# A change to a kernel

A Trainium2 kernel in Tile. Each change is traced through the code before it is run; then its result is given, and at the end why.

## The inputs

From the reference program:

~~~python
D_MODEL = 1024
BATCH = 1
SEQ = 512
DEPTH = 2
GRID_W = 64
CTX_LEN = 256
HEAD_DIM = 64
ATTN_W = D_MODEL // 2
N_Q_HEADS = ATTN_W // HEAD_DIM
N_KV_HEADS = max(1, N_Q_HEADS // 4)
GQA_GROUP = N_Q_HEADS // N_KV_HEADS
KV_W = N_KV_HEADS * HEAD_DIM
ROPE_AXIS_DIM = HEAD_DIM // 2
ROPE_THETA = 10000.0
Q_BLOCK = 128
FOURIER_W = D_MODEL // 4
FOURIER_GROUPS = 4
FOURIER_GROUP_DIM = FOURIER_W // FOURIER_GROUPS
HYENA_W = D_MODEL - ATTN_W - FOURIER_W
HYENA_BANDS = 16
HYENA_EMB = 1 + 2 * HYENA_BANDS
HYENA_FILTER_W = 64
HYENA_FAST_DECAY = 0.3
HYENA_SLOW_DECAY = 1.5
HYENA_TARGET = 1e-2
MIX_W = ATTN_W + FOURIER_W + HYENA_W
Q0 = 0
K0 = ATTN_W
V0 = K0 + KV_W
F0 = V0 + KV_W
H0 = F0 + FOURIER_W
IN_W = H0 + 3 * HYENA_W
D_FF = int(math.ceil(8 * D_MODEL / 3 / 128)) * 128
NORM_EPS = 1e-6
DEPTH_2 = 1
N_HEADS_DIL = D_MODEL // (2 * HEAD_DIM)
N_HEADS_NA = D_MODEL // (2 * HEAD_DIM)
WIDTH_DIL = N_HEADS_DIL * HEAD_DIM
WIDTH_NA = N_HEADS_NA * HEAD_DIM
NA_Q_ROWS = 4
def setup_inputs(seed=0):
    out = dict(first_inputs(seed))
    for name, value in second_inputs(seed + 1).items():
        if name != "x":
            out[name + "_2"] = value
    return out
def setup_inputs(seed=0):
    import zlib
    import numpy as np
    out = dict(_drawn_inputs(seed))
    spreads = {}
    factors = {'g_q': 8.0,
     'g_k': 8.0,
     'b_hy_conv': 7.871,
     'hy_b1': 2.955,
     'hy_fr1': 8.0,
     'hy_b2': 3.051,
     'hy_fr2': 8.0,
     'b_ffn_conv': 2.693,
     'g_out_dil_2': 3.976,
     'g_out_na_2': 4.962,
     'norm_ffn_g_2': 3.495,
     'b_group_2': 8.0,
     'b_router_2': 8.0,
     'norm_final_g_2': 2.915}
    for name, (base, spread) in spreads.items():
        noise = np.random.default_rng([zlib.crc32(name.encode()), seed]).standard_normal(out[name].shape)
        drawn = base * np.exp(spread * noise) if base else spread * noise
        out[name] = jnp.asarray(drawn.astype(out[name].dtype))
    for name, factor in factors.items():
        out[name] = (out[name] * factor).astype(out[name].dtype)
    return out
~~~

## The kernel

This version passes the check below. Parts that the changes do not touch are left out, as marked.

~~~python
import math
from collections import deque
from contextlib import contextmanager
import numpy as np
import concourse.bass as bass
import concourse.tile as tile
from concourse import mybir
F32 = mybir.dt.float32
F32R = mybir.dt.float32r
I32 = mybir.dt.int32
BF16 = mybir.dt.bfloat16
AF = mybir.ActivationFunctionType
# ... lines 13 to 33 left out
def consts():
# ... lines 35 to 87 left out
    rp = np.stack([cos, sin], 0).astype(f).reshape(2, 4, 128, 64)
# ... lines 89 to 114 left out
    def add(s, name, a):
        a = np.asarray(a)
        if a.shape[0] < 128:
            a = np.concatenate([a, np.zeros((128 - a.shape[0],) + a.shape[1:], a.dtype)], 0)
        s.off[name] = (s.n, a.shape[1])
        s.parts.append(a)
        s.n += a.shape[1]
# ... lines 122 to 126 left out
    I = {k: np.asarray(v) for k, v in I.items()}
# ... lines 128 to 201 left out
class FM:
    def __init__(s, K, nb, c=True, name="f"):
# ... lines 204 to 217 left out
    def part(s, p, kb, g):
        return s.xb(p, kb) if g == "x" else s.cb(p, kb)
# ... lines 220 to 225 left out
class Kern:
    def __init__(K, tc, A, off, out, dbg=None):
        K.tc, K.nc, K.A, K.off, K.out = tc, tc.nc, A, off, out
        K.dbg = dbg or {}
        K.n = 0
        K.bal = 0.0
        K.gate = None
        K.marks = []
    def pg(K, shape, dt, name):
        return K.pp.tile(shape, dt, tag="pg", name=name)
    def bank(K, shape, dt=F32, name="ps", tag="b"):
        return K.ps.tile(shape, dt, tag=tag, name=name, bufs=K.PS[tag])
    @contextmanager
    def psum(K, **tags):
        with K.tc.tile_pool(name="ps", bufs=1, space=PSUM, reuse_waits="tile") as K.ps:
            K.PS = tags
            yield
    def sm(K, shape, name, dt=F32, bufs=4):
        return K.sp.tile(shape, dt, tag=name, name=name, bufs=bufs)
    def t2(K, shape, name, dt=F32):
        return K.sq.tile(shape, dt, tag="t2", name=name, bufs=K.B_t2)
    def te(K, shape, name, dt=F32):
        return K.sq.tile(shape, dt, tag="te", name=name, bufs=K.B_te)
    def v(K, name, a=0, b=None):
# ... lines 250 to 260 left out
        K.lastmm = mm(out, st[1], mv[0], start=False, stop=stop)
    def wload(K, src, pg=None, off=None, pool=False):
        nc = K.nc
        raw = K.wp.tile([128, 1024], F32, tag="raw", name="raw", bufs=K.NRAW)
# ... lines 265 to 274 left out
        (nc.gpsimd if pool else nc.vector).tensor_tensor(lo, raw, hi.bitcast(F32), op=ALU.subtract)
# ... lines 276 to 279 left out
    def split(K, hi, lo, src, eng=None):
        nc = K.nc
        nc.scalar.activation(hi, src, AF.Copy)
        (eng or nc.vector).tensor_tensor(lo, src, hi.bitcast(F32), op=ALU.subtract)
    def rsqrt(K, v, n, mul, add, name="rs", bufs=4):
        nc = K.nc
        s = K.sm([128, n], name + "s", bufs=bufs)
        nc.vector.tensor_scalar(s, v, mul, add, op0=ALU.mult, op1=ALU.add)
# ... lines 288 to 290 left out
    def setup(K):
        nc, A = K.nc, K.A
        nv = A["cv"].shape[1]
        K.cv = K.cp.tile([128, nv], F32, name="cv")
        nc.sync.dma_start(K.cv, A["cv"])
        K.ident = K.cp.tile([128, 128], F32, name="ident")
        nc.sync.dma_start(K.ident, A["ident"])
        K.identr = K.cp.tile([128, 128], F32R, name="identr")
        nc.vector.tensor_copy(K.identr, K.ident)
        K.nf = 0
        K.sgn = K.cp.tile([128, 19], F32, name="sgn")
        nc.sync.dma_start(K.sgn, A["sgn"])
        K.alt = K.cp.tile([128, 4, 4], F32R, name="alt")
        nc.vector.tensor_copy(K.alt.rearrange("p a b -> p (a b)"), K.sgn[:, 0:16])
        K.hyrn = [[None, None], [None, None]]
        K.hyk = [[None, None], [None, None]]
        K.hyq = [[None, None], [None, None]]
        K.cs = K.cp.tile([128, 8, 32], F32, name="cs")
# ... lines 309 to 311 left out
        K.mhalf = K.cp.tile([128, 16], F32, name="mhalf")
        nc.vector.memset(K.mhalf, -0.5)
        K.md = [[K.dp.tile([2, 1024], F32, name=f"md{i}{g}") if g in (2, 5) else None for g in range(6)] for i in range(2)]
        K.mc = [[None if g in (2, 5) else K.cp.tile([128, 8, 2], F32, name=f"mc{i}{g}") for g in range(6)] for i in range(2)]
        K.xd = K.dp.tile([768, 1024], F32, name="xd")
    def setup3(K):
        K.rope = K.cp.tile([128, 2, 4, 64], F32, name="rope")
# ... lines 319 to 323 left out
    def mod(K, i, groups, ahead=False, tag="m"):
# ... lines 325 to 362 left out
        K.nc.scalar.activation(junk, src, AF.Square, accum_out=ss)
    def to_h(K, xs, tb0, h, cols, dst=None):
# ... lines 365 to 369 left out
        xn = []
# ... lines 371 to 376 left out
        A, B = cols
# ... lines 378 to 400 left out
    def gated(K, ins, gate=None):
# ... lines 402 to 406 left out
    def ldr(K, shape, name, src, pg=None):
# ... lines 408 to 412 left out
    def tt(K, out, a, b, op):
        K.bal += K.share
        if K.bal >= 1.0:
            K.bal -= 1.0
            K.nc.gpsimd.tensor_tensor(out, a, b, op=op)
        else:
            K.nc.vector.tensor_tensor(out, a, b, op=op)
    def butterfly(K, X, sg, names, pg=None):
        A, B = X
        pg = pg or K.pg
        Va = pg([128, 2, 2, 256], F32, names + "a")
        Vb = pg([128, 2, 2, 256], F32, names + "b")
        add, sub = ALU.add, ALU.subtract
# ... lines 426 to 433 left out
    def sums(K, P, names, pg=None):
# ... lines 435 to 446 left out
        nc.vector.tensor_scalar(a, ps, b, fr, op0=ALU.add, op1=ALU.mult)
# ... lines 448 to 457 left out
    def whi(K, shape, dt, name):
        return K.wp.tile(shape, dt, tag="whi", name=name, bufs=K.NW)
    def wlo(K, shape, dt, name):
        return K.wp.tile(shape, dt, tag="wlo", name=name, bufs=K.NW)
# ... lines 462 to 502 left out
    def filter(K, i, g, h2, w3, dec, hf):
# ... lines 504 to 541 left out
        ae = K.te([128, 512], "altr")[:nb]
        nc.scalar.activation(ae, alt, AF.Copy)
        fin = K.bank([128, 24], name="fin")
# ... lines 545 to 554 left out
        K.hyrn[i][g] = rn
# ... lines 556 to 559 left out
        K.hyq[i][g] = e
# ... lines 561 to 567 left out
        if nb == 4:
            V = K.butterfly(K.sums(Fs, "ksum", K.whi), 1, "kv", K.whi)
        else:
# ... lines 571 to 573 left out
            V = [t]
        kd = K.dp.tile([len(V), 128, 1024], F32, name=f"hyk{i}{g}")
        K.hyk[i][g] = kd
# ... lines 577 to 581 left out
        nc.scalar.activation(dst, ps, AF.Identity, scale=w[1], bias=w[3])
        nc.vector.scalar_tensor_tensor(dst[:, 1:n], ps[:, 0:n - 1], w[0], dst[:, 1:n], op0=ALU.mult, op1=ALU.add)
        nc.vector.scalar_tensor_tensor(dst[:, 0:n - 1], ps[:, 1:n], w[2], dst[:, 0:n - 1], op0=ALU.mult, op1=ALU.add)
    def fm_prod(K, h, w, g, tag="b"):
        n = 512 if g == "x" else 256
        ps = K.bank([128, n], name="fps", tag=tag)
# ... lines 588 to 590 left out
    def mixer_in(K, i, pair, h, last):
# ... lines 592 to 626 left out
        for tb in range(6):
# ... lines 628 to 632 left out
            nc.scalar.activation(kr[tb // 4][:, tb % 4].rearrange("p h d -> p (h d)"), ps[:, 0:128], AF.Copy)
            V = q.V[0][:, tb] if tb < 4 else q.V[1][:, tb - 4]
            pv = ps[:, 128:256].rearrange("p (h d) -> p h d", d=64)
            if last:
                nc.scalar.activation(V, pv, AF.Copy)
            else:
              nc.scalar.activation(V[:, :, 0], pv, AF.Copy)
              nc.vector.tensor_tensor(V[:, :, 1], pv, V[:, :, 0].bitcast(F32), op=ALU.subtract)
# ... lines 641 to 644 left out
        K.fd = K.dp.tile([6, 128, 1024], F32, name=f"fd{i}")
        for b in range(2):
            w = K.wk(K.wload(A["win"][i, 6 + b]), 128)
            for g in gs:
# ... lines 649 to 651 left out
                K.split(hi, lo, ps)
                for p, t in enumerate((hi, lo)):
# ... lines 654 to 676 left out
        K.gate = K.lastmm
        return q
    def rot(K, z, x, tv, shape):
# ... lines 680 to 682 left out
        T, H = shape
        for hf in range(2):
            for a in range(2):
                if T == 1:
                    K.nc.gpsimd.tensor_tensor(zv[:, 0, :, a, hf], xv[:, 0, :, a, 1 - hf],
                                              tv[:, :, a, hf].to_broadcast([128, H, 16]), op=ALU.mult)
                else:
                    K.nc.gpsimd.tensor_tensor(zv[:, :, :, a, hf], xv[:, :, :, a, 1 - hf],
                                              tv[:, :, a, hf].unsqueeze(2).to_broadcast([128, T, H, 16]), op=ALU.mult)
    def q_steps(K, i, q, ps, tb, T1, T2):
# ... lines 693 to 698 left out
        def s1():
            nc.scalar.activation(x2.rearrange("p a b -> p (a b)"), ps, AF.Copy)
            nc.scalar.activation(y2.rearrange("p a b -> p (a b)"), ps, AF.Square)
            nc.vector.tensor_reduce(ss, y2, axis=AX.X, op=ALU.add)
            st["r"] = K.rsqrt(ss, 8, 1.0, 64 * EPS, "qr", bufs=2)
        def s2():
            if tb < 4:
                z = K.t2([128, 1, 8, 64], "qz")
                K.rot(z, x, T2[:, 0, tb:tb + 1], (1, 8))
                nc.vector.tensor_tensor(y2, x2, T1[:, 0, tb].unsqueeze(1).to_broadcast([128, 8, 64]), op=ALU.mult)
                nc.vector.tensor_tensor(y2, y2, z[:, 0], op=ALU.add)
            else:
                nc.vector.tensor_tensor(y2, x2, K.v(f"gq{i}").unsqueeze(1).to_broadcast([128, 8, 64]), op=ALU.mult)
            nc.vector.tensor_tensor(y2, y2, st["r"].unsqueeze(2).to_broadcast([128, 8, 64]), op=ALU.mult)
        def s3():
            c0 = (tb % 4) * 128
            for hq in range(2):
                t = K.t2([128, 4, 2, 64], "qt", F32R)
                yv = y2[:, 4 * hq:4 * hq + 4]
                nc.scalar.activation(t[:, :, 0], yv, AF.Copy)
                nc.vector.tensor_tensor(t[:, :, 1], yv, t[:, :, 0].bitcast(F32), op=ALU.subtract)
# ... lines 720 to 722 left out
                if tb < 4:
                    for b in range(2):
                        K.ev(q.Qx[2 * hq + b][:, :, c0:c0 + 128], pt[:, 2 * b:2 * b + 2].bitcast(F32))
                else:
                    K.ev(q.Qc[hq][:, :, c0:c0 + 128], pt.bitcast(F32))
        return [s1, s2, s3]
    def k_steps(K, i, q, x, c, T1, T2):
        nc = K.nc
        T = 2 if c else 4
# ... lines 732 to 735 left out
        def s1():
            nc.scalar.activation(y, x, AF.Square)
            nc.vector.tensor_reduce(ss, y, axis=AX.X, op=ALU.add)
            st["r"] = K.rsqrt(ss.rearrange("p t h -> p (t h)"), 2 * T, 1.0 / 64, EPS, "kr", bufs=2).rearrange("p (t h) -> p t h", h=2)
        def s2():
            if not c:
                z = K.t2([128, 4, 2, 64], "kz")
                K.rot(z, x, T2[:, 1], (4, 2))
                nc.vector.tensor_tensor(y, x, T1[:, 1].unsqueeze(2).to_broadcast([128, 4, 2, 64]), op=ALU.mult)
                nc.vector.tensor_tensor(y, y, z, op=ALU.add)
            else:
                g = K.v(f"gk{i}")
                nc.vector.tensor_tensor(y.rearrange("p t h d -> p (t h) d"), x.rearrange("p t h d -> p (t h) d"),
                                        g.unsqueeze(1).to_broadcast([128, 2 * T, 64]), op=ALU.mult)
            nc.vector.tensor_tensor(y, y, st["r"].unsqueeze(3).to_broadcast([128, T, 2, 64]), op=ALU.mult)
        def s3(tb):
            t = K.t2([128, 2, 2, 2, 64], "kt", F32R)
            yv = y[:, tb].unsqueeze(2).to_broadcast([128, 2, 2, 64])
            nc.scalar.activation(t[:, 0], yv, AF.Copy)
            nc.vector.tensor_tensor(t[:, 1], yv, t[:, 0].bitcast(F32), op=ALU.subtract)
# ... lines 756 to 759 left out
            for a in range(2):
                dst = ((q.KHc, q.KLc) if c else (q.KHx, q.KLx))[a]
                K.ev(dst[:, :, tb * 128:tb * 128 + 128], pt[:, 2 * a:2 * a + 2].bitcast(F32))
# ... lines 763 to 782 left out
    def ev(K, dst, src):
        K.n += 1
        if K.n % 2:
            K.nc.scalar.activation(dst, src, AF.Copy)
        else:
            K.nc.vector.tensor_copy(dst, src)
    def attn_unit(K, q, main, extra, vmain, vextra, dst, f32=False):
# ... lines 790 to 793 left out
        for j in range(2):
            n, kh, kl, bias, _ = main[j]
            s = K.bank([128, 512], name="sps", tag="S")[:, :n]
# ... lines 797 to 799 left out
            if bias is None:
                nc.vector.tensor_reduce(mx[:, 0, j:j + 1], s, axis=AX.X, op=ALU.max, negate=True)
            else:
                nc.vector.tensor_tensor_reduce(out=e, in0=s, in1=bias, scale=-1.0, scalar=1e38, op0=ALU.add, op1=ALU.min,
                                               accum_out=mx[:, 0, j:j + 1])
                s = e
            E.append(e)
            sp.append(s)
        nm = mx[:, 0]
        if extra:
            sx = K.bank([128, 2, 256], name="sxps", tag="S")
            ex = K.te([128, 2, 256], "Ex")
# ... lines 812 to 814 left out
            nc.vector.tensor_reduce(mx[:, 1], sx, axis=AX.X, op=ALU.max, negate=True)
            nm = K.sm([128, 2], "nm")
            nc.vector.tensor_tensor(nm, mx[:, 0], mx[:, 1], op=ALU.min)
        sm = K.sm([128, 2, 2], "smx")
        for j in range(2):
            nc.scalar.activation(E[j], sp[j], AF.Exp, bias=nm[:, j:j + 1], scale=1.0 if main[j][3] is None else -1.0,
                                 accum_out=sm[:, 0, j:j + 1])
        if extra:
            for j in range(2):
                nc.scalar.activation(ex[:, j], sx[:, j], AF.Exp, bias=nm[:, j:j + 1], accum_out=sm[:, 1, j:j + 1])
            nc.vector.tensor_tensor(sm[:, 0], sm[:, 0], sm[:, 1], op=ALU.add)
        rr = K.sm([128, 2], "rr")
        nc.vector.reciprocal(rr, sm[:, 0])
        nb = len(vmain)
# ... lines 829 to 835 stand in the diff
                for t, e, n in ((p[:, 0:4], E[j], 4), (p[:, 4:6], ex[:, j], 2)):
                    pt = K.bank([128, 4, 128], name="ptp", tag="T")[:, :n]
                    for b in range(n):
                        nc.tensor.transpose(pt[:, b], e[:, b * 128:b * 128 + 128], K.ident)
                    K.ev(t, pt)
                for b in range(6):
                    K.mark = nc.tensor.matmul(po[64 * j:64 * j + 64], vmain[b] if b < 4 else vextra[b - 4], p[:, b], start=b == 0, stop=b == 5, tile_position=(0, 64 * j))
            dst(po, None)
            return
        hi = K.pg([128, 4, 256], F32R, "pth")
        lo = K.pg([128, 4, 256], F32R, "ptl")
        for j in range(2):
# ... lines 848 to 850 left out
            nc.gpsimd.tensor_tensor(E[j], E[j], rr[:, j:j + 1].to_broadcast([128, n]), op=ALU.mult)
            pt = K.bank([128, 4, 128], name="ptp", tag="T")
            for b in range(nj):
                nc.tensor.transpose(pt[:, b], E[j][:, b * 128:b * 128 + 128], K.ident)
            c = slice(j * 128, j * 128 + 128)
            K.split(hi[:, o:o + nj, c], lo[:, o:o + nj, c], pt[:, :nj])
        if extra:
            for j in range(2):
                nc.gpsimd.tensor_tensor(ex[:, j], ex[:, j], rr[:, j:j + 1].to_broadcast([128, 256]), op=ALU.mult)
            pt = K.bank([128, 2, 2, 128], name="ptx", tag="T")
            for j in range(2):
                for b in range(2):
                    nc.tensor.transpose(pt[:, b, j], ex[:, j, b * 128:b * 128 + 128], K.ident)
            xl = K.pg([128, 2, 2, 256], F32R, "ptx")
            v = pt.rearrange("p b j c -> p b (j c)")
            K.split(xl[:, 0], xl[:, 1], v)
        po = K.bank([128, 256], name="po", tag="o")
        mm = []
        for b in range(nb):
            js = [j for j in range(2) if main[j][4] <= b < main[j][4] + main[j][0] // 128]
            c = slice(js[0] * 128, js[-1] * 128 + 128)
            for t in (hi, lo):
                mm.append((po[:, c], vmain[b], t[:, b, c], len(js)))
        if extra:
            for b in range(2):
                for p in range(2):
                    mm.append((po, vextra[b], xl[:, p, b], 2))
        mm.sort(key=lambda t: -t[3])
        for j, (o, v, t, _) in enumerate(mm):
            K.mark = nc.tensor.matmul(o, v, t, start=(j == 0), stop=(j == len(mm) - 1))
        t = K.t2([64, 256], "pvl")
        nc.scalar.activation(t, po[64:128], AF.Copy)
# ... lines 883 to 890 left out
    def attention(K, i, q, mixA, last):
        nc = K.nc
        V = [[[t[:, b, kvh] if last else t[:, b, kvh].rearrange("p a b -> p (a b)") for b in range(n)] for t, n in zip(q.V, (4, 2))]
             for kvh in range(2)]
        def out(hi, lo):
            def dst(a, b):
                if b is None:
                    K.split(hi, lo, a)
                    return
                f = K.t2([128, 128], "pvf")
                for hh in range(2):
                    c = slice(hh * 128, hh * 128 + 128)
                    nc.vector.tensor_tensor(f[64 * hh:64 * hh + 64], a[:, c], b[:, c], op=ALU.add)
                K.split(hi, lo, f)
            return dst
        for qb in range(4 if last else 6):
            for hp in range(4):
# ... lines 908 to 910 left out
                c = slice(qb % 4 * 128, qb % 4 * 128 + 128)
# ... lines 912 to 918 left out
    def fourier(K, i, out, last, pg, t2):
# ... lines 920 to 923 left out
        wf = t2([128, 2, 256], "wf")
        nc.sync.dma_start(wf.rearrange("p a b -> p (a b)"), A["wfour"][i])
        wr = pg([128, 2, 2, 256], F32R, "wr")
        K.split(wr[:, 0], wr[:, 1], wf)
        tf = [[K.ldr([128, 2, 384], f"tf{p}{j}", A["ftab"][2 * p + j], pg) for j in range(2)] for p in range(2)]
        W = pg([128, 2, 512], F32R, "Wh"), pg([128, 2, 512], F32R, "Wl")
        for b in range(2):
# ... lines 931 to 934 left out
            K.split(W[0][:, b], W[1][:, b], ps)
        yield
        for g in (["x"] if last else ["x", "c"]):
            nb = 4 if g == "x" else 2
            ab = []
            for r in range(nb):
                if r % 2 == 0:
                    tl = [pg([128, 2, 512], F32R, f"ab{z}") for z in range(2)]
                ps = K.bank([128, 512], name="abps")
                for b in range(2):
                    st = tuple((Fx[z][:, b] if g == "x" else Fc[:, z, b])[:, r:r + nb * 127 + 1:nb] for z in range(2))
                    K.mm3(ps, st, (W[0][:, b], W[1][:, b]), b == 0, b == 1)
                K.split(tl[0][:, r % 2], tl[1][:, r % 2], ps)
                ab.append((tl[0][:, r % 2], tl[1][:, r % 2]))
                if r % 2:
                    yield
            for ob in range(2):
# ... lines 952 to 964 left out
                y = t2([128, 512], "foy")
                if g == "x":
                    e = t2([128, 2, 256], "foe")
                    nc.scalar.activation(e[:, 0, 0:128], P[2][:, 0:128], AF.Copy)
                    nc.scalar.activation(e[:, 1], P[3], AF.Copy)
                    ac = t2([128, 2, 256], "foac")
                    nc.vector.tensor_tensor(ac[:, 0, 0:128], P[0][:, 0:128], e[:, 0, 0:128], op=ALU.add)
                    nc.vector.tensor_tensor(ac[:, 0, 128:256], P[0][:, 0:128], e[:, 0, 0:128], op=ALU.subtract)
                    nc.vector.tensor_tensor(ac[:, 1, 0:128], P[1][:, 0:128], e[:, 1, 0:128], op=ALU.add)
                    nc.vector.tensor_tensor(ac[:, 1, 128:256], P[1][:, 128:256], e[:, 1, 128:256], op=ALU.subtract)
                    nc.gpsimd.tensor_tensor(y[:, 0:256], ac[:, 0], ac[:, 1], op=ALU.add)
                    nc.vector.tensor_tensor(y[:, 256:512], ac[:, 0], ac[:, 1], op=ALU.subtract)
                else:
                    m = 2.0 ** 0.5
                    y = y[:, 0:256]
                    e = t2([128, 128], "foe")
                    nc.scalar.activation(e, P[0][:, 0:128], AF.Copy, scale=m)
                    nc.vector.scalar_tensor_tensor(y[:, 0:128], P[1][:, 0:128], m, e, op0=ALU.mult, op1=ALU.add)
                    nc.vector.scalar_tensor_tensor(y[:, 128:256], P[1][:, 0:128], -m, e, op0=ALU.mult, op1=ALU.add)
                K.split(out.part(0, ob, g), out.part(1, ob, g), y)
                yield
    def hyena(K, i, out, last, pg, t2):
# ... lines 987 to 989 left out
        for gi, g in enumerate(["x"] if last else ["x", "c"]):
# ... lines 991 to 1002 left out
            for j in range(nb // 2):
                t = pg([128, 2, 2, 256], F32, f"kt{j}")
                K.gated(nc.sync.dma_start(t.rearrange("p a b c -> p (a b c)"), K.hyk[i][gi][j]))
                kt.append(t)
            ut = [pg([128, 4, 256], F32R, f"ut{z}") for z in range(2)]
            for r in range(nb):
                ps = K.bank([128, 256], name="utp")
                for cb in range(2):
                    nc.tensor.transpose(ps[:, cb * 128:cb * 128 + 128], u[:, cb, r:r + nb * 127 + 1:nb], K.ident)
                K.split(ut[0][:, r], ut[1][:, r], ps)
# ... lines 1013 to 1015 left out
            for j in range(nb // 2):
                t = pg([128, 2, 2, 256], F32, f"us{j}")
                e = t2([128, 2, 256], "hue")
                for r in (j, j + nb // 2):
# ... lines 1020 to 1023 left out
                    if r == j:
                        nc.scalar.activation(e, ps, AF.Copy)
                nc.vector.tensor_tensor(t[:, 0], e, ps, op=ALU.add)
                nc.vector.tensor_tensor(t[:, 1], e, ps, op=ALU.subtract)
                Sm.append(t)
                yield
            V = K.butterfly(Sm, 1, "uv", pg) if nb == 4 else Sm
            yield
            for v, k in zip(V, kt):
                m = pg([128, 2, 2, 256], F32, "um")
                for j in range(2):
                    K.tt(m[:, j], v[:, j], k[:, j, 1].unsqueeze(1).to_broadcast([128, 2, 256]), ALU.mult)
                    K.tt(v[:, j], v[:, j], k[:, j, 0].unsqueeze(1).to_broadcast([128, 2, 256]), ALU.mult)
                    K.tt(v[:, j, 0], v[:, j, 0], m[:, j, 1], ALU.subtract)
                    K.tt(v[:, j, 1], v[:, j, 1], m[:, j, 0], ALU.add)
                    yield
            if nb == 4:
                Z = [V[0][:, 0], V[0][:, 1], V[1][:, 0], V[1][:, 1]]
# ... lines 1042 to 1094 left out
    def down(K, y, tbs, items, first, tag="b"):
        nc = K.nc
        n = len(items)
        for tb in tbs:
# ... lines 1099 to 1113 left out
        xs = {}
        for tb in tbs:
# ... lines 1116 to 1118 left out
    def pair(K, i, w, p, y, xs, h, G, cols, last=False):
        nc = K.nc
        tb = (2 * p, 2 * p + 1)
# ... lines 1122 to 1135 left out
        K.to_h([xs[t] for t in tb], tb[0], h, cols, ys)
# ... lines 1137 to 1186 left out
        K.gate = K.lastmm
# ... lines 1188 to 1195 left out
        K.share = 0.5 if last else 0.3
# ... lines 1197 to 1201 left out
            return tc.tile_pool(name="wp", bufs=1)
# ... lines 1203 to 1240 left out
                                K.ya = K.wp.tile([128, 1024], F32, tag="raw", name="ya", bufs=K.NRAW)
# ... lines 1242 to 1267 left out
                    return fx.tile(shape, dt, tag="ft", name=name, bufs=4)
# ... lines 1269 to 1306 left out
        K.xs = K.xload(tbs, i == 0)
        K.G = K.grows(i, 0, i == 1)
        K.down(y, tbs, [((lambda tb, b=b: (mixF if b < 2 else mixH).st(b % 2, tb)), ws[b]) for b in range(4)], False)
    def second(K, h):
        nc, A = K.nc, K.A
        y, xs, G = K.y, K.xs, K.G
        K.mf = [K.pg([128, 2, 512], F32, f"mf{b}") for b in range(4)]
        K.acc = [K.t2([128, 512], f"acc{b}") for b in range(2)]
        mix = FM(K, 8, False, "mix2")
        with K.psum(S=3, T=2, o=1, b=2):
            K.phase("win2")
            wv = [K.wk(K.wload(A["win2"][8 + j], K.px), 512) for j in range(4)]
            V = []
            for p in range(2):
                K.pair(1, 1, p, y, xs, h, G, (K.v("gm2"), None), True)
                for kb in (2 * p, 2 * p + 1):
# ... lines 1323 to 1325 left out
                    V.append(K.vsplit(ps))
# ... lines 1327 to 1332 left out
            for n in range(8):
# ... lines 1334 to 1340 left out
                if n == 7:
                    K.w2raw = []
                    for k in range(4):
                        t = K.pg([128, 1024], F32, "w2raw")
                        nc.sync.dma_start(t, A["wout2"][4 + k])
                        K.w2raw.append(t)
# ... lines 1347 to 1361 left out
                if n == 3:
                    V = []
                    for kb in range(4):
                        ps = K.bank([128, 512], name="vps")
                        for j in range(4):
                            nc.tensor.transpose(ps[:, j * 128:j * 128 + 128], vf[j][:, kb * 128:kb * 128 + 128], K.ident)
                        V.append(K.vsplit(ps))
# ... lines 1369 to 1371 left out
        ps = K.bank([128, 4], name="oss")
        for tb in range(4):
            K.nc.tensor.matmul(ps[:, tb:tb + 1], K.acc[br][:, tb * 128:tb * 128 + 128], K.sgn[:, 16:17], start=True, stop=True)
        return K.rsqrt(ps, 4, 1.0 / 512, EPS, "or")
    def out2(K, x, mix, k0, tb, ws, r):
        n = len(ws)
        for hf in range(2):
            c = slice(hf * 512, hf * 512 + 512)
# ... lines 1380 to 1383 left out
    def vsplit(K, ps):
        t = K.pg([128, 8, 2, 64], F32R, "v2")
        pv = ps.rearrange("p (h d) -> p h d", d=64)
        K.split(t[:, :, 0], t[:, :, 1], pv)
# ... lines 1388 to 1394 left out
    def vna(K, j, h, vf):
        w = K.wk(K.wload(K.A["win2"][20 + j]), 128)
        ps = K.fm_prod(h, w, "x")
# ... lines 1398 to 1400 left out
        K.nc.scalar.activation(K.loc(t), K.perm(ps), AF.Copy)
        vf.append(t)
    def mix_split(K, mix, b):
# ... lines 1404 to 1406 left out
        K.nc.scalar.activation(hi, f, AF.Copy, scale=gain)
        K.nc.vector.scalar_tensor_tensor(lo, f, gain, hi.bitcast(F32), op0=ALU.mult, op1=ALU.subtract)
    def head_steps(K, n, h, T):
        nc, A = K.nc, K.A
        br, hp = divmod(n, 4)
        T[n] = [None] * 4
        def qk(s):
# ... lines 1414 to 1416 left out
            lo = K.px([128, 2, 512], F32R, "s2l") if s else K.t2([128, 512], "qlo", F32R)
            for hh in range(2):
                r, o = slice(64 * hh, 64 * hh + 64), slice(64 - 64 * hh, 128 - 64 * hh)
# ... lines 1420 to 1423 left out
                nc.scalar.activation(hv, src, AF.Copy, scale=sc)
                nc.vector.scalar_tensor_tensor(lv, src, sc, hv.bitcast(F32), op0=ALU.mult, op1=ALU.subtract)
# ... lines 1426 to 1433 left out
        def bias():
            bt = []
            for hh in range(2):
                b = K.pg([128, 896], F32, "b2")
                if br == 0:
                    sl = 2.0 ** (-8.0 * (2 * hp + hh + 1) / 8.0)
                    nc.vector.scalar_tensor_tensor(b, K.dt[0], sl, K.dt[1], op0=ALU.mult, op1=ALU.add)
                else:
                    K.gated(nc.sync.dma_start(b, A["rpb"][2 * hp + hh]))
                bt.append(b)
            T[n][3] = bt
        return [lambda: qk(0), lambda: qk(1), bias]
    def heads(K, n, T, V, side):
# ... lines 1447 to 1451 left out
        for qp in range(2):
# ... lines 1453 to 1456 left out
            for hh in range(2):
                main = []
                k0 = 0
                for j in range(2):
# ... lines 1461 to 1466 left out
                    main.append((m, KH[:, hh, kb * 128:kb * 128 + m], KL[:, hh, kb * 128:kb * 128 + m], bt[hh][:, o:o + m], kb - k0))
                nb = 4 if br == 0 else 3
                vst = [V[k0 + b][:, 2 * hp + hh].rearrange("p a b -> p (a b)") for b in range(nb)]
                def dst(a, b, hh=hh):
                    r = slice(64 * hh, 64 * hh + 64)
# ... lines 1472 to 1478 left out
            else:
                sq = K.t2([128, 256], "pvs")
                nc.gpsimd.tensor_tensor(locv(sq), f, f, op=ALU.mult)
                nc.gpsimd.tensor_tensor(tokv(acc), tokv(acc), locv(sq), op=ALU.add)
    def second_tail(K, mix, xs):
        nc, A = K.nc, K.A
        mo = K.pg([128, 512], F32, "moec")
        nc.sync.dma_start(mo, A["moec"])
        wr = K.pg([128, 8, 20], F32, "wrt")
        nc.sync.dma_start(wr.rearrange("p k n -> p (k n)"), A["wrt"])
        nc.gpsimd.tensor_tensor(wr, wr, K.v("gf2").unsqueeze(2).to_broadcast([128, 8, 20]), op=ALU.mult)
        K.eqm = K.rp.tile([128, 256], BF16, name="eqm")
        nc.scalar.activation(K.eqm, mo[:, 128:384], AF.Copy)
        lg = K.rp.tile([128, 4, 20], F32, name="rlg")
# ... lines 1493 to 1499 stand in the diff
        ro = K.branch_norm(1)
        K.wstream(5)
        for tb in range(4):
            K.out2(xs[tb], mix, 4, tb, ws, ro[:, tb:tb + 1])
# ... lines 1504 to 1523 stand in the diff
            if tb < 3:
                nc.gpsimd.tensor_tensor(xs[tb], xs[tb], G, op=ALU.mult)
                nc.scalar.activation(xs[tb], xs[tb], AF.Copy, scale=r)
            else:
                nc.vector.scalar_tensor_tensor(xs[tb], xs[tb], r, G, op0=ALU.mult, op1=ALU.mult)
            nc.sync.dma_start(K.out[tb * 128:tb * 128 + 128, :], xs[tb])
    def route_in(K, x, tb, gf, xnd, wr, lt, lg):
        nc = K.nc
        xt = K.pg([128, 8, 128], F32, "xt")
        for h in range(2):
            ps = K.bank([128, 4, 128], name="rxt", tag="T")
            for k in range(4):
                nc.tensor.transpose(ps[:, k], x[:, (4 * h + k) * 128:(4 * h + k) * 128 + 128], K.ident)
            K.ev(xt[:, 4 * h:4 * h + 4], ps)
        for k in range(8):
            nc.tensor.matmul(lt[:, tb], xt[:, k], wr[:, k], start=(k == 0), stop=(k == 7))
        ss = K.sm([128, 1], "mss")
        K.sumsq(x, ss)
        r = K.rsqrt(ss, 1, 1.0 / D, EPS, "mr")
        nc.vector.scalar_tensor_tensor(lg[:, tb], lt[:, tb], r, K.v("bgr"), op0=ALU.mult, op1=ALU.add)
# ... lines 1544 to 1550 stand in the diff
        red = nc.vector.tensor_reduce
        def sm(shape, name, dt=F32):
            return K.rp.tile([128] + shape, dt, name=name)
        io, e16, r15, tok, dsc, wc = mo[:, 0:128], mo[:, 384:400], mo[:, 400:416], mo[:, 416:420], mo[:, 420:424], mo[:, 424:466]
        dv = dsc.unsqueeze(1).to_broadcast([128, 4, 4])
        def first_max(v, name):
            m, o, t = sm([4], name + "m"), sm([4, 4], name + "o"), sm([4], name + "t")
            red(m, v, axis=AX.X, op=ALU.max)
            tt(o, v, m.unsqueeze(2).to_broadcast([128, 4, 4]), op=ALU.is_equal)
            tt(o, o, dv, op=ALU.mult)
            red(t, o, axis=AX.X, op=ALU.max)
            tt(o, o, t.unsqueeze(2).to_broadcast([128, 4, 4]), op=ALU.is_equal)
            return m, o
        gm, go = first_max(lg[:, :, 0:4], "rg")
        ge, gw = sm([4, 4], "rge"), sm([4], "rgw")
        tt(ge, lg[:, :, 0:4], gm.unsqueeze(2).to_broadcast([128, 4, 4]), op=ALU.subtract)
        nc.scalar.activation(ge, ge, AF.Exp)
        tmp = sm([4, 4, 4], "rtmp")
        tt(tmp, lg[:, :, 4:20].rearrange("p t (g e) -> p t e g", g=4), go.unsqueeze(2).to_broadcast([128, 4, 4, 4]), op=ALU.mult)
        el = sm([4, 4], "rel")
        red(el, tmp, axis=AX.X, op=ALU.add)
        m1, o1 = first_max(el, "ra")
        e2 = sm([4, 4], "re2")
        stt(e2, o1, -1e30, el, op0=ALU.mult, op1=ALU.add)
        m2, o2 = first_max(e2, "rb")
        OH = sm([2, 4, 4, 4], "roh")
        for c, o in enumerate((o1, o2)):
            tt(OH[:, c], o.unsqueeze(2).to_broadcast([128, 4, 4, 4]), go.unsqueeze(3).to_broadcast([128, 4, 4, 4]), op=ALU.mult)
        OH = OH.rearrange("p c t g e -> p c (t g e)")
        M = sm([64], "rM", BF16)
        tt(M, OH[:, 0], OH[:, 1], op=ALU.add)
# ... lines 1582 to 1592 left out
        ts(ov, n, 128.0, None, op0=ALU.is_gt)
        stt(ov, n, 256.0, ov, op0=ALU.is_gt, op1=ALU.add)
        stt(ov, n, 384.0, ov, op0=ALU.is_gt, op1=ALU.add)
        a = o
        for j, d in enumerate((1, 2, 4, 8)):
            b = sm([32], f"rp{j}")
            nc.vector.memset(b[:, 0:16], 0.0)
            tt(b[:, 16:32], a[:, 16:32], a[:, 16 - d:32 - d], op=ALU.add)
# ... lines 1601 to 1603 left out
        nov = sm([1], "rnov", I32)
        nc.vector.tensor_copy(nov, inc[:, 15:16])
        g, hi = sm([64], "rg1"), sm([64], "rhi")
        ts(g, rk, 128.0, None, op0=ALU.is_ge)
        stt(hi, rk, 256.0, g, op0=ALU.is_ge, op1=ALU.add)
        stt(hi, rk, 384.0, hi, op0=ALU.is_ge, op1=ALU.add)
        d = sm([16], "rd")
        tt(d, pre, r15, op=ALU.add)
        g4 = g.rearrange("p (t e) -> p t e", e=16)
        tt(g4, g4, d.unsqueeze(1).to_broadcast([128, 4, 16]), op=ALU.mult)
        tt(g4, g4, e16.unsqueeze(1).to_broadcast([128, 4, 16]), op=ALU.add)
        X = sm([2, 64], "rX")
        tt(X[:, 0], g, hi, op=ALU.add)
        stt(X[:, 1], hi, -128.0, rk, op0=ALU.mult, op1=ALU.add)
        P = sm([2, 2, 64], "rP")
        for c in range(2):
            tt(P[:, c], X, OH[:, c].unsqueeze(1).to_broadcast([128, 2, 64]), op=ALU.mult)
        S = sm([2, 2, 4], "rS")
        red(S, P.rearrange("p c x (t e) -> p c x t e", e=16), axis=AX.X, op=ALU.add)
# ... lines 1623 to 1630 stand in the diff
        pi = K.bank([128, 24], name="ridx", tag="r2")
        for j in range(8):
            nc.tensor.matmul(pi, B[:, j], At[:, j // 4, j % 4], start=(j == 0), stop=(j == 7))
        idx = sm([24], "ridx", I32)
        nc.vector.tensor_copy(idx, pi)
        j7 = io[:, 0:7].unsqueeze(2).to_broadcast([128, 7, 16])
        u, w = sm([7, 16], "ru"), sm([7, 16], "rw7")
        tt(u, j7, pre.unsqueeze(1).to_broadcast([128, 7, 16]), op=ALU.is_ge)
        tt(w, j7, inc.unsqueeze(1).to_broadcast([128, 7, 16]), op=ALU.is_lt)
        tt(u, u, w, op=ALU.mult)
        tt(u, u, e16.unsqueeze(1).to_broadcast([128, 7, 16]), op=ALU.mult)
        ex = sm([7], "rex")
        red(ex, u, axis=AX.X, op=ALU.add)
        wrow = sm([7, 6], "rwr", I32)
        stt(wrow, ex.unsqueeze(2).to_broadcast([128, 7, 6]), 768.0, wc.rearrange("p (j c) -> p j c", c=6), op0=ALU.mult, op1=ALU.add)
        red(gw, ge, axis=AX.X, op=ALU.add)
        nc.vector.reciprocal(gw, gw)
        W = sm([2, 4], "rw")
        dd, s = sm([4], "rdd"), sm([4], "rs1")
        tt(dd, m2, m1, op=ALU.subtract)
        nc.scalar.activation(dd, dd, AF.Exp)
        ts(s, dd, 1.0, None, op0=ALU.add)
# ... lines 1653 to 1661 stand in the diff
        if K.nraw % 2 == 0 or j >= 19:
            raw = K.wp.tile([128, 1024], F32, tag="raw", name="raw", bufs=K.NRAW)
        else:
            raw = K.pg([128, 1024], F32, "rawp")
        if j < 16:
            nc.sync.dma_start(raw, A["wexp"][(6 * j + c) * 128:(6 * j + c + 1) * 128, :])
        else:
            nc.gpsimd.indirect_dma_start(out=raw, out_offset=None, in_=A["wexp"],
                                         in_offset=bass.IndirectOffsetOnAxis(ap=K.wrow[:, j - 16, c:c + 1], axis=0))
        return raw
    def wstream(K, depth):
        while len(K.wq) < depth and K.wn < 19 * 6:
            j, c = K.order[K.wn // 6], K.wn % 6
            K.wq.append((c, j, K.wraw(j, c)))
            K.wn += 1
    def wconv(K, raw, pool, pg=False):
# ... lines 1678 to 1680 left out
        else:
            hi = K.wp.tile([128, 1024], F32R, tag="whi", name="whi", bufs=K.NW)
            lo = K.wp.tile([128, 1024], F32R, tag="wlo", name="wlo", bufs=K.NW)
        nc.scalar.activation(hi, raw, AF.Copy)
        (nc.gpsimd if pool else nc.vector).tensor_tensor(lo, raw, hi.bitcast(F32), op=ALU.subtract)
        return hi, lo
    def wnext(K, j, cs):
        out = []
        for c in cs:
            c_, j_, raw = K.wq.popleft()
            assert (c_, j_) == (c, j)
# ... lines 1692 to 1698 stand in the diff
                return [K.wconv(K.wraw(j, c), False) for c in cs]
        def load(j):
            x = K.pg([128, 1024], F32, "xg")
            nc.gpsimd.indirect_dma_start(out=x, out_offset=None, in_=xnd,
                                         in_offset=bass.IndirectOffsetOnAxis(ap=idx[:, j:j + 1], axis=0))
            return x
        def rows(x):
            t = [K.pg([128, 8, 128], F32R, f"xgt{p}") for p in range(2)]
            for h in range(2):
                ps = K.bank([128, 4, 128], name="xgp", tag="T")
                for k in range(4):
# ... lines 1710 to 1722 stand in the diff
            for k in range(2):
                nc.tensor.transpose(pt[:, k], a[:, k * 128:k * 128 + 128], K.ident)
            s = K.t2([128, 2, 2, 128], "mas", F32R)
# ... lines 1726 to 1739 stand in the diff
        prev = None
        for i, j in enumerate(tiles):
# ... lines 1742 to 1753 stand in the diff
    def build(K):
        tc = K.tc
        K.NRAW, K.NW, K.NRM, K.B_t2, K.B_te = 4, 4, 2, 8, 6
        NP = 26
        with tc.tile_pool(name="cp", bufs=1) as K.cp, tc.tile_pool(name="sp", bufs=1) as K.sp, \
             tc.tile_pool(name="pp", bufs=NP) as K.pp, tc.tile_pool(name="dp", bufs=1, space=DRAM) as K.dp:
            K.setup()
            with tc.tile_pool(name="sq", bufs=1) as K.sq:
                with tc.tile_pool(name="rm", bufs=1) as K.rm:
                    K.layer(0)
                K.layer(1)
                with tc.tile_pool(name="wp2", bufs=1) as K.wp:
                    K.NRAW, K.NW, K.NPX = 2, 2, 8
                    mix, xs = K.second(FM(K, 8, False, "h"))
            with tc.tile_pool(name="wp3", bufs=1) as K.wp, tc.tile_pool(name="sq2", bufs=1) as K.sq, tc.tile_pool(name="rp", bufs=1) as K.rp, K.psum(b=2, T=2, g=2, r=1, r2=1):
                K.NRAW, K.NW, K.B_t2 = 9, 4, 4
                K.nraw, K.wn, K.wq, K.wrow, K.WDEPTH = 0, 0, deque(), None, 18
                K.order = list(range(10)) + [16, 17, 18] + list(range(10, 16))
# ... lines 1772 to 1786 left out
~~~

## The check

Each version is built for the chip and then run in the instruction-level simulator with its race detector on. The run must end, and the outputs must be finite and agree with the reference within bounds. A version can fail by a data race, a semaphore race, a deadlock, NaN or inf, wrong values, a read of memory that it has not written, or a refusal by the build. The simulator fills memory that was never written with NaN and refuses most reads of bytes that still belong to an earlier tile. Tile gives a tile its slot at its first write; tiles of one tag take their slots in the order in which the code first writes them, while other ready work may be reordered; a deadlock over slots is found when the kernel is built.

## Change 1, to the kernel above

~~~diff
--- before.py
+++ after.py
@@ -829,7 +829,7 @@
         if f32:
             for j in range(2):
                 nc.gpsimd.tensor_tensor(E[j], E[j], rr[:, j:j + 1].to_broadcast([128, 512]), op=ALU.mult)
-                nc.gpsimd.tensor_tensor(ex[:, j], ex[:, j], rr[:, j:j + 1].to_broadcast([128, 256]), op=ALU.mult)
+                nc.scalar.activation(ex[:, j], ex[:, j], AF.Copy, scale=rr[:, j:j + 1])
             po = K.bank([128, 128], name="po", tag="o")
             for j in range(2):
                 p = K.pg([128, 6, 128], F32, "ptf")
@@ -1493,7 +1493,11 @@
         G = K.row(A["grow"][1:2], "gfin")
         gf = K.row(A["grow"][0:1], "gf2")
         xnd = K.dp.tile([512, 1024], F32, name="xnd")
-        K.yb = K.dp.tile([23 * 128, 1024], F32, name="yb")
+        K.yb = [K.dp.tile([n * 128 + 1, 1024], F32, name=f"yb{n}") for n in (17, 4)]
+        z = K.pg([1, 1024], F32, "zrow")
+        nc.gpsimd.memset(z, 0.0)
+        for n, y in zip((17, 4), K.yb):
+            nc.scalar.dma_start(y[n * 128:n * 128 + 1, :], z)
         lt = K.bank([128, 4, 20], name="rtp", tag="r")
         K.phase("wout2")
         ws = [K.wconv(t, False) for t in K.w2raw]
@@ -1504,20 +1508,72 @@
             K.route_in(xs[tb], tb, gf, xnd, wr, lt, lg)
         K.phase('route')
         K.wstream(K.WDEPTH)
-        W, idx, wrow, pos, nov = K.route(lg, mo)
+        idx, wrow, pos, tl, sl, wsl, nov = K.route(lg, mo)
         K.phase('moe')
         K.wrow = wrow
-        K.moe(K.order, xnd, idx, wrow, K.wnext)
+        fin = K.order[-2:]
+        S = K.pg([128, 2, 4, 128], F32R, "fS")
+        T = {}
+        def scatter_from():
+            io = mo[:, 0:128]
+            for z, j in enumerate(fin):
+                m, u = K.rp.tile([128, 2, 4], F32, name=f"fm{z}"), K.rp.tile([128, 4], F32, name=f"fu{z}")
+                nc.vector.tensor_scalar(m, tl, float(j), None, op0=ALU.is_equal)
+                t = K.rp.tile([128, 2, 4], F32, name=f"ft{z}")
+                nc.vector.scalar_tensor_tensor(t, sl, 1.0, m, op0=ALU.add, op1=ALU.mult)
+                nc.vector.tensor_tensor(u, t[:, 0], t[:, 1], op=ALU.add)
+                nc.vector.tensor_scalar(u, u, 1.0, None, op0=ALU.subtract)
+                o = K.pg([128, 4, 128], F32, "fo")
+                nc.vector.tensor_tensor(o, io.unsqueeze(1).to_broadcast([128, 4, 128]), u.unsqueeze(2).to_broadcast([128, 4, 128]),
+                                        op=ALU.is_equal)
+                ps = K.bank([128, 4, 128], name="fsp", tag="T")
+                for b in range(4):
+                    nc.tensor.transpose(ps[:, b], o[:, b], K.ident)
+                K.ev(S[:, z], ps)
+        def gather(z, ahead):
+            def add(t, tb):
+                (nc.gpsimd if ahead and tb == 3 else nc.vector).tensor_tensor(xs[tb], xs[tb], t, op=ALU.add)
+            ts = []
+            for tb in range(4):
+                for c in range(2):
+                    if ahead:
+                        t = K.pg([128, 1024], F32, "yg")
+                    else:
+                        t = K.wp.tile([128, 1024], F32, tag="raw", name="raw", bufs=K.NRAW)
+                    nc.gpsimd.indirect_dma_start(out=t, out_offset=None, in_=K.yb[z],
+                                                 in_offset=bass.IndirectOffsetOnAxis(ap=pos[z][:, c, tb:tb + 1], axis=0))
+                    if ahead:
+                        ts.append((t, tb))
+                    else:
+                        add(t, tb)
+            for t in ts:
+                add(*t)
+        def part(ps, tb, h, z):
+            for p in range(2):
+                nc.tensor.matmul(ps, S[:, z, tb], T[z][p][:, h * 512:h * 512 + 512], start=(z == 0 and p == 0), stop=(z == 1 and p == 1))
+        def rest():
+            gather(0, True)
+            for tb in range(2):
+                for h in range(2):
+                    K.early[tb, h] = K.bank([128, 512], name="fsc", tag="Tg"[h])
+                    part(K.early[tb, h], tb, h, 0)
+        K.early = {}
+        K.moe(K.order, xnd, idx, wsl, K.wnext, fin, T, scatter_from, rest)
+        for tb in range(4):
+            for h in range(2):
+                ps = K.early.get((tb, h))
+                if ps is None:
+                    ps = K.bank([128, 512], name="fsc")
+                    part(ps, tb, h, 0)
+                part(ps, tb, h, 1)
+                c = slice(h * 512, h * 512 + 512)
+                nc.vector.tensor_tensor(xs[tb][:, c], xs[tb][:, c], ps, op=ALU.add)
         rv = nc.values_load(nov[0:1, 0:1], min_val=0, max_val=7)
         with K.tc.If(rv > 3):
-            K.moe(range(19, 23), xnd, idx, wrow)
+            K.moe(range(19, 23), xnd, idx, wsl)
+            gather(1, False)
         K.phase('final')
         for tb in range(4):
-            for c in range(2):
-                t = K.pg([128, 1024], F32, "yg")
-                nc.gpsimd.indirect_dma_start(out=t, out_offset=None, in_=K.yb,
-                                             in_offset=bass.IndirectOffsetOnAxis(ap=pos[:, c, tb:tb + 1], axis=0))
-                nc.vector.scalar_tensor_tensor(xs[tb], t, W[:, c, tb:tb + 1], xs[tb], op0=ALU.mult, op1=ALU.add)
             ss = K.sm([128, 1], "fss")
             K.sumsq(xs[tb], ss)
             r = K.rsqrt(ss, 1, 1.0 / D, EPS, "fr")
@@ -1544,7 +1600,6 @@
         xn = K.pg([128, 1024], F32, "xn")
         nc.vector.scalar_tensor_tensor(xn, x, r, gf, op0=ALU.mult, op1=ALU.mult)
         nc.sync.dma_start(xnd[tb * 128:tb * 128 + 128, :], xn)
-        nc.sync.dma_start(K.yb[(19 + tb) * 128:(20 + tb) * 128, :], xn)
     def route(K, lg, mo):
         nc = K.nc
         tt, ts, stt = nc.vector.tensor_tensor, nc.vector.tensor_scalar, nc.vector.scalar_tensor_tensor
@@ -1623,8 +1678,8 @@
         At = sm([2, 4, 24], "rA", F32R)
         B = K.pg([128, 8, 128], F32R, "rB")
         tl, sl = S[:, :, 0], S[:, :, 1]
-        for c in range(2):
-            a = sm([4, 24], f"rAe{c}")
+        ae = [sm([4, 24], f"rAe{c}") for c in range(2)]
+        for c, a in enumerate(ae):
             tt(a, io[:, 0:24].unsqueeze(1).to_broadcast([128, 4, 24]), tl[:, c].unsqueeze(2).to_broadcast([128, 4, 24]), op=ALU.is_equal)
             tt(At[:, c], a, tok.unsqueeze(2).to_broadcast([128, 4, 24]), op=ALU.mult)
             tt(B[:, 4 * c:4 * c + 4], io.unsqueeze(1).to_broadcast([128, 4, 128]), sl[:, c].unsqueeze(2).to_broadcast([128, 4, 128]), op=ALU.is_equal)
@@ -1653,9 +1708,29 @@
         nc.vector.reciprocal(s, s)
         tt(W[:, 0], s, gw, op=ALU.mult)
         tt(W[:, 1], W[:, 0], dd, op=ALU.mult)
-        pos = sm([2, 4], "rpos", I32)
-        stt(pos, tl, 128.0, sl, op0=ALU.mult, op1=ALU.add)
-        return W, idx, wrow, pos, nov
+        aw = K.t2([128, 2, 4, 24], "raw_")
+        for c in range(2):
+            tt(aw[:, c], ae[c], W[:, c].unsqueeze(2).to_broadcast([128, 4, 24]), op=ALU.mult)
+        ap = K.t2([128, 2, 2, 4, 24], "rap", F32R)
+        K.split(ap[:, 0], ap[:, 1], aw)
+        pw = K.bank([128, 24], name="rwsl", tag="r")
+        for j in range(16):
+            nc.tensor.matmul(pw, B[:, j % 8], ap[:, j // 8, j % 8 // 4, j % 4], start=(j == 0), stop=(j == 15))
+        wsl = sm([24], "rwsl")
+        nc.vector.tensor_copy(wsl, pw)
+        p, u, m = sm([2, 4], "rpp"), sm([2, 4], "rpu"), sm([2, 2, 4], "rpm")
+        Z = (17 * 128.0, 4 * 128.0)
+        stt(p, tl, 128.0, sl, op0=ALU.mult, op1=ALU.add)
+        ts(u, tl, 15.5, None, op0=ALU.is_gt)
+        stt(u, tl, 18.5, u, op0=ALU.is_lt, op1=ALU.mult)
+        stt(m[:, 0], tl, 13.5, u, op0=ALU.is_lt, op1=ALU.add)
+        ts(m[:, 1], tl, 18.5, None, op0=ALU.is_gt)
+        pi2 = sm([2, 2, 4], "rpos", I32)
+        stt(u, u, -256.0, p, op0=ALU.mult, op1=ALU.add)
+        for z, (q, d) in enumerate(((u, 0.0), (p, 19 * 128.0))):
+            stt(m[:, z], q, Z[z] + d, m[:, z], op0=ALU.subtract, op1=ALU.mult)
+            ts(pi2[:, z], m[:, z], Z[z], None, op0=ALU.add)
+        return idx, wrow, (pi2[:, 0], pi2[:, 1]), tl, sl, wsl, nov
     def wraw(K, j, c):
         nc, A = K.nc, K.A
         K.nraw += 1
@@ -1692,7 +1767,7 @@
             out.append(K.wconv(raw, j < 16 and c == (2 if j == K.order[-1] else 2 + 3 * (c > 3)), c > 3))
             K.wstream(K.WDEPTH)
         return out
-    def moe(K, tiles, xnd, idx, wrow, weights=None):
+    def moe(K, tiles, xnd, idx, wsl, weights=None, fin=(), T=None, mid=None, rest=None):
         nc, A = K.nc, K.A
         if not weights:
             def weights(j, cs):
@@ -1710,13 +1785,13 @@
                     nc.tensor.transpose(ps[:, k], x[:, (4 * h + k) * 128:(4 * h + k) * 128 + 128], K.ident)
                 K.split(t[0][:, 4 * h:4 * h + 4], t[1][:, 4 * h:4 * h + 4], ps)
             return t
-        def up(t, w):
+        def up(j, t, w):
             ps = K.bank([128, 512], name="gups", tag="g")
             for k in range(8):
                 K.mm3(ps, (t[0][:, k], t[1][:, k]), (w[k // 2][0][:, k % 2], w[k // 2][1][:, k % 2]), k == 0, k == 7)
             a = K.t2([128, 256], "ma")
             nc.scalar.activation(a, ps[:, 0:256], AF.Silu)
-            nc.vector.tensor_tensor(a, a, ps[:, 256:512], op=ALU.mult)
+            nc.vector.scalar_tensor_tensor(a, a, wsl[:, j:j + 1], ps[:, 256:512], op0=ALU.mult, op1=ALU.mult)
             return a
         def act(a):
             pt = K.bank([128, 2, 128], name="mat", tag="T")
@@ -1726,14 +1801,22 @@
             K.split(s[:, 0], s[:, 1], pt)
             return s
         def down(j, s, w):
-            y = K.pg([128, 1024], F32, "yt")
+            if j in fin:
+                T[fin.index(j)] = y = [K.pg([128, 1024], F32R, f"yf{p}") for p in range(2)]
+            else:
+                y = K.pg([128, 1024], F32, "yt")
             for h in range(2):
                 c = slice(h * 512, h * 512 + 512)
                 ps = K.bank([128, 512], name="mdps", tag="b")
                 for k in range(2):
                     K.mm3(ps, (s[:, 0, k], s[:, 1, k]), (w[k][0][:, c], w[k][1][:, c]), k == 0, k == 1)
-                K.ev(y[:, c], ps)
-            nc.scalar.dma_start(K.yb[j * 128:j * 128 + 128, :], y)
+                if j in fin:
+                    K.split(y[0][:, c], y[1][:, c], ps)
+                else:
+                    K.ev(y[:, c], ps)
+            if j not in fin:
+                z, r = (0, j - 2 * (j > 15)) if j < 19 else (1, j - 19)
+                nc.scalar.dma_start(K.yb[z][r * 128:r * 128 + 128, :], y)
         tiles = list(tiles)
         xs = deque(load(j) for j in tiles[:2])
         t = rows(xs.popleft())
@@ -1742,12 +1825,16 @@
             if i + 2 < len(tiles):
                 xs.append(load(tiles[i + 2]))
             w = [K.wk(v, 512) for v in weights(j, range(4))]
-            a = up(t, w)
+            a = up(j, t, w)
             if xs:
                 t = rows(xs.popleft())
             if prev:
                 down(*prev)
             prev = (j, act(a), weights(j, (4, 5)))
+            if mid and i == 4:
+                mid()
+        if rest:
+            rest()
         down(*prev)
     def px(K, shape, dt, name):
         return K.wp.tile(shape, dt, tag="px", name=name, bufs=K.NPX)
~~~

### Trace

1. Hunks in order.
- H1: the `ex` scaling moves from GpSimd to a ScalarE Copy with pointer scale `rr`.
- H2: `K.yb` becomes two DRAM tiles of 2177 and 513 rows; the last row of each is zeroed from `z` (tag `pg`).
- H3: `route` returns new names; adds `S`, `scatter_from`, `gather`, `part`, `rest`; `K.early` banks in tags "T" and "g"; tail banks in tag "b"; `gather(1)` goes inside the `If`; the final gather is removed.
- H4: the prefill of `yb` rows 19·128 to 23·128 is removed.
- H5: `ae` is kept as a list.
- H6: `aw`, `ap` (tag `t2`), `pw` (tag "r"), `wsl`, two position tables.
- H7 to H10: `up` applies `wsl`; `down` keeps tiles 14 and 15 in `T` and remaps rows; `mid` runs at i = 4, `rest` before the last `down`.

2. H1: `ex` is SBUF (`K.te`), `rr` an SBUF fp32 column written by `reciprocal`. ScalarE takes per-partition pointer scales. Its neighbours are the Exp calls and `K.ev`; Tile orders the read of `rr`. The product is the same.

3. Row map. `order` = 0..9, 16, 17, 18, 10..15, so `fin` = [14, 15]. `r = j - 2 * (j > 15)`: 0..13 give 0..13; 16, 17, 18 give 14, 15, 16. All 17 blocks of `yb[0]` are written, plus zero row 2176.
Positions, with p = 128·tl + sl: u = 1 for tl 16..18; m0 = 1 for tl ≤ 13 or u. After `stt(u, u, -256.0, p)`, pos0 = (q − 2176)·m0 + 2176.
- tl = 0, sl = 5: row 5.
- tl = 18, sl = 127: 2431 − 256 = 2175, in range.
- tl = 14, 15 or ≥ 19: row 2176.
For z = 1, Z + d = 512 + 2432, so tl = 19, sl = 0 gives 0, tl = 22, sl = 127 gives 511, all others 512. Overflow numbering: `e16` added to (pre + r15) must give 16 + pre, which matches `wrow[:, j - 16]`.

4. Does removing H4's prefill expose unwritten DRAM? Before, one gather outside the `If` viewed a tile whose blocks 19..22 were written only inside it. Now `yb[1]` is read only by `gather(1, False)`, inside the `If`, after `moe(range(19, 23))` writes its four blocks; row 512 comes from `z`. `gather(0)` runs in `rest` at the end of trip i = 18. Tile 13 (i = 16) is written by `down(*prev)` in trip 17; trip 18 runs `down(14)`, which writes no DRAM. Every block is written before the gather in program order.

5. `wsl`: matmul j pairs `B[:, j % 8]` (index 4c + t) with `ap[:, j // 8, c, t]`, hi then lo. pw[slot, tile] is the weight of the token there, and 0 for empty slots. An empty slot has idx 0, gathers a finite row and is scaled to zero. `pw` reuses the one "r" bank after `lt`, whose last reader is the `stt` into `lg` in `route_in`, upstream of all routing. `start=(j == 0)` clears the bits. The weight is linear through `down`, so scaling `a` per slot partition equals the old final scaling.

6. `scatter_from`: t = (sl + 1)·m, u = t0 + t1 − 1. The two choices are distinct experts, so at most one matches tile j; u is the slot or −1. `o[token, b, slot]` transposed gives S[slot, b, token]. In `part`, lhsT is [slot, token] and rhs `T[z][p]` is [slot, 512], so the output is [token, 512]. Values 0 and 1 are exact in F32R, written by `K.ev` as other F32R tiles are.

7. PSUM slots in the tail: b = 2, T = 2, g = 2, eight banks unchanged.
- "T": after `act(a)` of tile 15 come early[0,0] and early[1,0]. "g": after `up(15)` come early[0,1] and early[1,1]. Both tags are then fully held until the tail's adds.
- Does anything need T or g in between? `down(15)` uses only "mdps" in tag "b", and `K.split` needs no bank. The next T or g use is inside the `If`, after the adds.
- "b": two `mdps`, then four `fsc` banks for tb = 2, 3, each released by its own add.
No cycle arises. Each early group has its own bank, with `start` only at z = 0, p = 0, so the `down(15)` matmuls between the halves clear bits in other banks only. The Trainium skill's "PSUM — Partial Sum Buffer" says the flag clears only the bank holding the output.

8. Tag `pg`, 26 slots. Is there a cycle?
Steady state in `moe`: `raw` tiles outstanding are up to 18, and every second one is `rawp`, so about 9. `NW` = 4 takes four conversions; the `c > 3` pair uses `pg`, 4 tiles per expert, with two experts overlapping, 8. How the omitted lines 1678 to 1680 allocate is not printed. Add xs 4, G if `K.row` uses `pg` (not printed), `xg` 2 and `xgt` 2.
Worst point, at the second conversion pair of trip i: xs 4, G 1, weights of tile i 4 (those of i − 1 are released by `down(prev)` just before), `xgt` 2, `xg` 1, `rawp` about 9, total about 21. New long holders: `mo`, now live until `mid` at i = 4, and `S` from i = 4 on, with `fo` transient. `mo` ends soon after `S` begins, so the total rises by 1 to 2, and by 3 for a moment inside `mid`, to about 24, under 26. `B` lives only to the end of `route`.
At `rest` the weight stream is exhausted: xs 4, G 1, S 1, T[0] 2, tile 15's weights 4, `yg` 8, T[1] 2, total 22. The `yg` tiles are released by adds that depend only on the gathers.
Inside the `If`, `S` and `T` are dead, and `gather(1)` uses `raw` tiles, each released by its add.

9. Tag `t2`, 4 slots: `aw` is 768 B and `ap` 1536 B per partition, both released within `route`. `ap` may raise the tag's slot size from 1024 B (`ma`, `mas` is 2048 B); corrected: `mas` is 2·2·128·4 = 2048 B, so nothing grows. New `rp` tiles total a few hundred bytes, plus padding. The SBUF total cannot be formed from the printed lines.

10. Accesses to `xs[tb]`: the GpSimd add for tb = 3 touches SBUF only; the VectorE adds take one PSUM input. The order is route_in reads, gather adds, tail adds, `If` adds, final norm, each tracked on the tile. `z` on one partition is written by memset before both DMAs read it. `pos[z][:, c, tb:tb + 1]` is an I32 column written in `route`.

11. Weighing. No fault is certain on any schedule. The remaining risks, in order: a slot deadlock in `pg` if the unprinted allocations exceed the count of about 24; an SBUF refusal from the added small tiles. The riskiest new access is `gather(0, True)` reading all of `yb[0]`, closed by the `dma_start` in `down` covering blocks 0..16 before `rest()` and by the zero-row DMA. The version is expected to pass.

Verdict before the run: it passes the check (chance of passing: 72 in 100).

### Result

The version passed the check.

## Why change 1 passed

A near version deadlocked:

~~~text
DeadlockException: Deadlock detected!
Tile xg_20773 (needed by I-20772, BassTileConditionalBlock from kernel.py::1563) is waiting for a slot of tag 'pg' of pool 'pp' (bufs=26); only 5 of that tag's slots are held (by gfin_18109, x2_17813, x2_17872, x2_17934, x2_17993), but this control-flow block can't start until as many are free as its body uses.
If the tiles on a line above must be live at the same time, raise bufs= for their tag or give some of them another tag.
  line 1859, in kernel: with tile.TileContext(nc, schedule_with_timeline_sim=True) as tc:
~~~

From that version to this one (the hunks that bear on the fault; 4 others are left out):

~~~diff
--- before.py
+++ after.py
@@ -1531,19 +1531,27 @@
                     nc.tensor.transpose(ps[:, b], o[:, b], K.ident)
                 K.ev(S[:, z], ps)
-        def gather(p, pool):
-            ts = {}
+        def gather(z, ahead):
+            def add(t, tb):
+                (nc.gpsimd if ahead and tb == 3 else nc.vector).tensor_tensor(xs[tb], xs[tb], t, op=ALU.add)
+            ts = []
             for tb in range(4):
                 for c in range(2):
-                    t = ts[tb, c] = K.pg([128, 1024], F32, "yg")
-                    nc.gpsimd.indirect_dma_start(out=t, out_offset=None, in_=K.yb,
-                                                 in_offset=bass.IndirectOffsetOnAxis(ap=p[:, c, tb:tb + 1], axis=0))
-            for tb in range(4):
-                for c in range(2):
-                    (nc.gpsimd if pool and tb == 3 else nc.vector).tensor_tensor(xs[tb], xs[tb], ts[tb, c], op=ALU.add)
+                    if ahead:
+                        t = K.pg([128, 1024], F32, "yg")
+                    else:
+                        t = K.wp.tile([128, 1024], F32, tag="raw", name="raw", bufs=K.NRAW)
+                    nc.gpsimd.indirect_dma_start(out=t, out_offset=None, in_=K.yb[z],
+                                                 in_offset=bass.IndirectOffsetOnAxis(ap=pos[z][:, c, tb:tb + 1], axis=0))
+                    if ahead:
+                        ts.append((t, tb))
+                    else:
+                        add(t, tb)
+            for t in ts:
+                add(*t)
         def part(ps, tb, h, z):
             for p in range(2):
                 nc.tensor.matmul(ps, S[:, z, tb], T[z][p][:, h * 512:h * 512 + 512], start=(z == 0 and p == 0), stop=(z == 1 and p == 1))
         def rest():
-            gather(pos[0], True)
+            gather(0, True)
             for tb in range(2):
                 for h in range(2):
@@ -1561,7 +1569,8 @@
                 c = slice(h * 512, h * 512 + 512)
                 nc.vector.tensor_tensor(xs[tb][:, c], xs[tb][:, c], ps, op=ALU.add)
+        rv = nc.values_load(nov[0:1, 0:1], min_val=0, max_val=7)
         with K.tc.If(rv > 3):
             K.moe(range(19, 23), xnd, idx, wsl)
-            gather(pos[1], False)
+            gather(1, False)
         K.phase('final')
         for tb in range(4):
~~~

The tightest place is the start of `with K.tc.If(rv > 3):`. The rule comes from the near version's message: the block "can't start until as many are free as its body uses". Five `pg` tiles stay live across the block, `gfin` and four `x2`, so 26 − 5 = 21 slots are free.

`K.moe(range(19, 23), ...)` takes 4 `xg`, 8 `xgt` and 4 `yt` from `pg`, 16 in all. Its weights come from `K.wp`, through `j >= 19` in `wraw` and the default `pg=False` in `wconv`.

The near version's `gather` always wrote `t = ts[tb, c] = K.pg([128, 1024], F32, "yg")`. Called inside the block, that adds 8, and 24 exceeds 21. The message prints no demand figure. That the builder counts the body's tiles of a tag, up to its `bufs`, rather than the peak is likely: 24 and 16 fall on either side of 21, and the passing body's 32 `raw` tiles (24 in `moe`, 8 in `gather`) build with `NRAW` = 9.

In this version `gather(1, False)` takes the branch `t = K.wp.tile([128, 1024], F32, tag="raw", name="raw", bufs=K.NRAW)`, which leaves the `pg` demand at 16. No `raw` tile is held across the block, so all 9 `raw` slots are free at its start. The kernel before the change also allocated `yg` from `pg`, but after the block, where this rule does not apply. The version was not run on a chip.

The trace in hindsight. The trace missed the rule that decides the case. Step 8 noted that `gather(1)` "uses `raw` tiles", the saving line, but closed on release by the adds and never set the block's 16 `pg` tiles against 21 free slots. Steps 4 and 7 closed real risks correctly, though step 4 puts `rest` at the end of trip i = 18, while the code calls it after the loop; the order it relies on is the same. Step 4 also says that before the change blocks 19..22 were written only inside the `If`, but the removed prefill in `route_in` wrote them too.

Step 8's "total about 21" omits `yt` from `down(*prev)`: about 22, then about 25, still under 26.

Step 3's overflow numbering rested on unprinted constants and left out the `hi` added in `X[:, 0]`. Step 8 rested on left-out lines of `wconv` and `K.row`; the message shows `gfin` in `pg`. The pass settles both doubts of step 11, the `pg` deadlock and the SBUF refusal.

To carry over. When a change moves tile allocations into a `tc.If` body, count per tag the tiles the body allocates, at most `bufs`, and compare that with `bufs` minus the tiles held across the block: a count that fits meets this rule, and one above it is a likely deadlock, as here. A peak-liveness count does not answer this check.
